# A change to a kernel

A Trainium2 kernel in raw Bass. Each change is traced through the code before it is run; then its result is given, and at the end why.

## The inputs

From the reference program:

~~~python
D_MODEL = 1024
BATCH = 1
SEQ = 512
DEPTH = 1
N_HEADS = 8
HEAD_DIM = 64
ATTN_WIDTH = N_HEADS * HEAD_DIM
KV_RANK = 128
IDX_HEADS = 8
IDX_DIM = 64
TOPK_MAX = 256
Q_BLOCK = 128
CHUNK = 128
GMLP_GROUPS = 4
GMLP_GROUP_DIM = 128
GMLP_WIDTH = GMLP_GROUPS * GMLP_GROUP_DIM
NUM_BUCKETS = 32
MAX_DISTANCE = 128
N_GROUPS = 4
EXPERTS_PER_GROUP = 8
N_EXPERTS = N_GROUPS * EXPERTS_PER_GROUP
TOP_K_INNER = 2
D_FF_EXPERT = 256
EPS = 1e-6
IN_SIZES = (ATTN_WIDTH, KV_RANK, IDX_HEADS * IDX_DIM, IDX_DIM, IDX_HEADS, GMLP_WIDTH, GMLP_WIDTH, D_MODEL, D_MODEL)
IN_COLS = ATTN_WIDTH + KV_RANK + IDX_HEADS * IDX_DIM + IDX_DIM + IDX_HEADS + 2 * GMLP_WIDTH + 2 * D_MODEL
DEPTH_2 = 2
N_HEADS_2 = 16
ATTN_WIDTH_2 = N_HEADS_2 * HEAD_DIM
DILATED_PATTERNS = ((128, 1), (512, 4), (2048, 16))
N_GROUPS_2 = len(DILATED_PATTERNS)
FOX_Q_BLOCK = 128
ROT_DIM = HEAD_DIM // 4
ROPE_THETA = 500000.0
D_FF = -(-8 * D_MODEL // (3 * 256)) * 256
RMS_EPS = 1e-6
NEG_INF = -1e30
def setup_inputs(seed=0):
    out = dict(first_inputs(seed))
    for name, value in second_inputs(seed + 1).items():
        if name != "x":
            out[name + "_2"] = value
    return out
def setup_inputs(seed=0):
    import zlib
    import numpy as np
    out = dict(_drawn_inputs(seed))
    spreads = {}
    factors = {'kv_norm_g': 4.367,
     'ln_v_g': 8.0,
     'ln_v_b': 5.228,
     'b_spatial': 8.0,
     'norm1_g': 3.17,
     'router_expert_b': 2.69,
     'final_norm_g': 4.301,
     'a_norm_2': 8.0,
     'b_norm_2': 6.675,
     'final_norm_2': 7.146,
     'ffn_norm_2': 5.805}
    for name, (base, spread) in spreads.items():
        noise = np.random.default_rng([zlib.crc32(name.encode()), seed]).standard_normal(out[name].shape)
        drawn = base * np.exp(spread * noise) if base else spread * noise
        out[name] = __import__('jax').numpy.asarray(drawn.astype(out[name].dtype))
    for name, factor in factors.items():
        out[name] = (out[name] * factor).astype(out[name].dtype)
    return out
~~~

## The kernel

This version passes the check below. Parts that the changes do not touch are left out, as marked.

~~~python
import concourse.bass as bass
from concourse import mybir
from contextlib import ExitStack
F32 = mybir.dt.float32
F32R = mybir.dt.float32r
I32 = mybir.dt.int32
ALU = mybir.AluOpType
ACT = mybir.ActivationFunctionType
AXX = mybir.AxisListType.X
P = 128
T = 512
NT = T // P
D = 1024
KD = D // P
HALF = 512
HH = 8
DH = 64
NE = 32
NG = 4
EPG = NE // NG
FE = 256
# ... lines 22 to 26 left out
SCALE = DH ** -0.5
# ... lines 28 to 47 left out
B_PROJ = 17
B_WOUT = 21
B_DIL = 25
B_AOUT = 61
B_FFN = [65, 115]
B_FOX = 99
B_BOUT = 111
N_BLOCKS = 149
# ... lines 56 to 61 stand in the diff
    def at(name, kb, shape, dt=F32):
        return nc.alloc_sbuf_tensor_at(name, shape, dt, offset=int((kb + 16) * 1024))
    X = at("X", 1, [P, NT, D])
# ... lines 65 to 76 left out
    causal_r = small("causal_r", [P, P], F32R)
# ... lines 78 to 93 left out
    rsum = small("rsum", [P, 32])
    rinv = small("rinv", [P, 32])
# ... lines 96 to 105 left out
    h_high = at("h_high", 77, [P, KD, T], F32R)
    h_low = at("h_low", 93, [P, KD, T], F32R)
    AR = 109
    xn = at("xn", AR + 80, [P, NT, D])
# ... lines 110 to 112 left out
    PT = at("PT", AR + 94, [P, 2, T])
# ... lines 114 to 130 left out
    sc = at("sc", AR + 88, [P, 3, T])
# ... lines 132 to 177 left out
    qk = at("qk", AR, [P, 8, HALF])
    dqT = at("dqT", AR + 16, [P, 4, T])
    dkT = at("dkT", AR + 24, [P, 4, T])
    o_st = at("o_st", AR + 32, [P, NT, HALF])
    dV = at("dV", AR + 64, [P, 2, NT, HALF])
    rot = at("rot", AR + 40, [P, 4, 8, 8, 8])
    dsc = at("dsc", AR + 48, [P, 3, T])
    dPT = at("dPT", AR + 54, [P, 3, T])
    og = at("og", AR, [P, NT, 2, D])
    act_high = at("act_high", AR, [P, 8, T], F32R)
# ... lines 188 to 202 stand in the diff
    fz = at("fz", AR + 93.75, [P, NT, 16])
    fm = at("fm", AR + 94, [P, NT, 16])
    fe = at("fe", AR + 94.25, [P, NT, 16])
    c_tok = at("c_tok", AR + 94.5, [P, NT, 16])
    cT = at("cT", AR + 94.75, [16, T])
    d_band = nc.dram_tensor("d_band", [HH, P * BAND], F32, kind="Internal").ap()
    d_rows = nc.dram_tensor("d_rows", [2 * T, D], F32, kind="Internal").ap()
    d_y = nc.dram_tensor("d_y", [2 * T, D], F32, kind="Internal").ap()
    d_o = nc.dram_tensor("d_o", [2, T, D], F32, kind="Internal").ap()
    d_c = nc.dram_tensor("d_c", [16, T], F32, kind="Internal").ap()
    d_lse = nc.dram_tensor("d_lse", [3, T, 16], F32, kind="Internal").ap()
    bank = [ctx.enter_context(nc.psum_tensor(f"bank{i}", [P, 512], F32)) for i in range(8)]
    G = bank[0:4]
# ... lines 216 to 234 left out
    block_used = sem("block_used")
# ... lines 236 to 270 left out
    at_scores = sem("at_scores")
    at_read = sem("at_read")
    at_max = sem("at_max")
    at_prob = sem("at_prob")
    at_turned = sem("at_turned")
    at_copied = sem("at_copied")
    at_out = sem("at_out")
    at_done = sem("at_done")
# ... lines 279 to 363 left out
    fo_row = sem("fo_row")
    fo_row_stored = sem("fo_row_stored")
    fo_ncb = sem("fo_ncb")
    masks_made = sem("masks_made")
    ix_masked = sem("ix_masked")
    fo_out = sem("fo_out")
    fo_evac = sem("fo_evac")
    bo_out = sem("bo_out")
    bo_free = sem("bo_free")
# ... lines 373 to 381 left out
        return t[:, slot, :].rearrange("p (k n) -> p k n", k=k)
    TWO_NORMS = [(0, 0), (0, 1), (1, 0), (0, 2), (1, 1), (0, 3), (1, 2), (1, 3)]
    def first_head(q, heads):
# ... lines 385 to 393 stand in the diff
        return t[:, chunk, tile:T:NT]
    @block.sync
    def _(sp):
# ... lines 397 to 403 left out
        def load_wide(n, w, k0, col):
            dst = shaped(raw, n % 2, 4)
            load(n, n % 2, [(dst[:, 2 * i:2 * i + 2, :],
                             by_k(w)[:, k0 + 2 * i:k0 + 2 * i + 2, col:col + 512]) for i in range(2)])
        def load_tall(n, w, col):
            dst = shaped(raw, n % 2, 8)
            load(n, n % 2, [(dst[:, 4 * i:4 * i + 4, :],
                             by_k(w)[:, 4 * i:4 * i + 4, col:col + 256]) for i in range(2)])
        w_in = a["w_in"][0]
        for t in range(NT):
            sp.dma_start(X[:, t, :], a["x"][0, t * P:(t + 1) * P, :]).then_inc(tile_loaded[t], 16)
        sp.dma_start(cst[:, :], a["table"]).then_inc(cst_loaded, 16)
        sp.dma_start(ws_raw[:, :, :], a["w_spatial"][0].rearrange("g i j -> i g j")).then_inc(ws_loaded, 16)
        dst = shaped(raw, 0, 8)
# ... lines 418 to 420 left out
        for dst, src in ((onehot[:, :], a["buckets"]), (relb[:, :], a["rel_bias"])):
            sp.dma_start(dst, src).then_inc(band_vec_loaded, 16)
        for dst, src in ((lng[:, :], a["ln_v_g"]), (lnb[:, :], a["ln_v_b"])):
            sp.dma_start(dst, src.partition_broadcast(P)).then_inc(ln_loaded, 16)
# ... lines 425 to 436 left out
        sp.dma_start(bs_b[:, :, :].rearrange("p g i -> p (g i)"),
                     a["b_spatial"][0].rearrange("g i -> (g i)").partition_broadcast(P)).then_inc(bs_loaded, 16)
# ... lines 439 to 457 left out
        for half in range(2):
# ... lines 459 to 550 left out
        def ffn_loads(l):
            w_gu, w_dn = by_k(a["ffn_w_gu_2"][l]), a["ffn_w_down_2"][l]
            for r, chunks in enumerate(FF_ROUNDS):
# ... lines 554 to 561 left out
                for half in range(2):
                    for i in range(2):
                        n = n0 + chunks + 2 * half + i
                        k0, kn = FF_CHUNK[r] + 4 * i, min(4, chunks - 4 * i)
                        dst = shaped(raw, n % 2, 4)
                        src = by_k(w_dn)
                        load(n, n % 2, [(dst[:, k:k + kn // 2, :],
                                         src[:, k0 + k:k0 + k + kn // 2, 512 * half:512 * half + 512])
# ... lines 570 to 600 stand in the diff
            sp.wait_ge(nm_rows, 7 * NT + t + 1)
            sp.dma_start(a["out"][0, t * P:(t + 1) * P, :], xn[:, t, :]).then_inc(out_stored, 16)
        sp.wait_ge(out_stored, 16 * NT)
    @block.tensor
    def _(pe):
        def phase_mark():
            pe.drain().then_inc(phase_done, 1)
        def phase_end(k):
            phase_mark()
            pe.wait_ge(phase_done, 3 * k)
        def pass3(out, sta, mov, start, stop):
            pe.matmul(out, sta[0], mov[0], start=start, stop=False)
            pe.matmul(out, sta[0], mov[1], start=False, stop=False)
            return pe.matmul(out, sta[1], mov[0], start=False, stop=stop)
# ... lines 615 to 624 left out
        def weights(slot, k):
            return shaped(w_high, slot, k), shaped(w_low, slot, k)
        def block_ready(n):
            pe.wait_ge(low_done, n + 1)
# ... lines 629 to 637 left out
        def turn_norm(r, product):
            pe.wait_ge(nm_rows, NT * (r + 1))
            first = chunk[0]
            for c in range(KD + 2):
                if c >= 2:
                    pe.wait_ge(turn_free, first + c - 1)
# ... lines 644 to 646 left out
        def by_rows(n, mov_k, act, k0, kn, outs, free, done, start, stop, order=0):
            block_ready(n)
            wh, wl = weights(n % 2, mov_k)
# ... lines 650 to 662 left out
        hh = (h_high, h_low)
# ... lines 664 to 668 left out
        def tall(n, j0, before=None):
            block_ready(n)
            wh, wl = weights(n % 2, 8)
# ... lines 672 to 682 left out
        wh, wl = weights(0, 8)
# ... lines 684 to 707 left out
        for kh in range(2):
# ... lines 709 to 713 left out
        for qt in range(1, NT):
            for h in range(HH):
# ... lines 716 to 718 left out
                pe.matmul(SB[unit % 2][:, 0:(qt + 1) * P], qiT[rows, h // 2, qt * P:(qt + 1) * P],
                          kiT[rows, 0:(qt + 1) * P], start=True, stop=True).then_inc(ix_scores, 1)
# ... lines 721 to 723 left out
        with pe.Fori(0, 2) as it:
            for c in range(2):
                n = B_GATES + c
                pe.wait_ge(low_done, 2 * it + n + 1)
                wh, wl = weights(n % 2, 8)
                for m in range(2):
                    j = 20 + 2 * c + m
                    pe.wait_ge(in_evac, 4 * it + j - 7)
                    for k in range(KD):
                        cc = slice(m * P, (m + 1) * P)
# ... lines 734 to 748 left out
                                 start=True, stop=True)
            last.then_inc(gm_out, 1)
        for t in range(NT):
# ... lines 752 to 762 stand in the diff
                pe.matmul(S3[u % deep][:, 0:(qt + 1) * P], q_[rows, h // 2, qt * P:(qt + 1) * P],
                          k_[rows, h // 2, 0:(qt + 1) * P], start=True, stop=False)
                cols, adds = mask(qt, h)
                pe.matmul(S3[u % deep][:, cols], ident_r[:, :], adds, start=False, stop=True).then_inc(at_scores, 1)
            def turn_probs(u):
# ... lines 768 to 786 stand in the diff
                if u + deep < units:
                    scores(u + deep)
                if u >= 1:
                    times_values(u - 1)
# ... lines 791 to 800 stand in the diff
        def late_gate(i, k):
            j, n = 28 + i, B_GATES + 4 + i // 2
            if k == 0 and i % 2 == 0:
                block_ready(n)
            if k == 0 and i >= 2:
                pe.wait_ge(in_evac, j - 5)
            wh, wl = weights(n % 2, 8)
            cc = slice((i % 2) * P, (i % 2 + 1) * P)
            last = pass3(G[2 + i % 2][:, :], (wh[:, k, cc], wl[:, k, cc]),
                         (h_high[:, k, :], h_low[:, k, :]), k == 0, k == KD - 1)
            if k == KD - 1:
                last.then_inc(in_out, 1)
        def picked(qt, h):
            if h == 0:
                pe.wait_ge(ix_masked, qt + 1)
# ... lines 816 to 818 left out
        pe.wait_ge(at_done, NT)
        pe.wait_ge(at_copied, 32)
# ... lines 821 to 825 left out
        for b in range(4):
            block_ready(B_PROJ + b)
            wh, wl = weights((B_PROJ + b) % 2, 4)
            src0 = 0 if b % 2 == 0 else 4
            for m in range(4):
                if b:
                    pe.wait_ge(pj_free, 4 * (b - 1) + m + 1)
                for k in range(4):
                    cc = slice(m * P, (m + 1) * P)
# ... lines 835 to 838 left out
        def rows_out(n0, act, out, free, before=None):
# ... lines 840 to 1038 left out
        def swiglu(l):
            for r, chunks in enumerate(FF_ROUNDS):
# ... lines 1041 to 1045 left out
                def first_block(k):
# ... lines 1047 to 1050 left out
                    wh, wl = weights(n0 % 2, 8)
                    for m in range(2):
                        cc = slice(m * P, (m + 1) * P)
# ... lines 1054 to 1057 left out
                def up(i, peeled):
                    for c in range(1 if peeled else 0, 2):
                        pe.wait_ge(low_done, n0 + c + 1 + 2 * i)
                        wh, wl = weights((n0 + c) % 2, 8)
                        if not peeled or f0:
                            pe.wait_ge(ff_mul, f0 + c - 1 + 2 * i)
                        for m in range(2):
                            cc = slice(m * P, (m + 1) * P)
# ... lines 1066 to 1078 left out
                for half in range(2):
                    outs = bank[4:8] if half == 0 else bank[0:4]
                    for i in range(2):
                        n = n0 + chunks + 2 * half + i
                        kn = min(4, chunks - 4 * i)
                        if half == 0:
                            pe.wait_ge(ff_low, f0 + 4 * i + kn)
# ... lines 1086 to 1088 left out
        def first_fox(k):
            if k == 0:
                block_ready(B_FOX)
            wh, wl = weights(B_FOX % 2, 8)
            for m in range(2):
                cc = slice(m * P, (m + 1) * P)
                last = pass3(G[2 + m][:, :], (wh[:, k, cc], wl[:, k, cc]), (h_high[:, k, :], h_low[:, k, :]),
                             k == 0, k == KD - 1)
                if k == KD - 1:
                    last.then_inc(fo_out, 1)
        turn_norm(5, first_fox)
        pe.wait_ge(fo_lowd, 1)
        for t in range(NT):
# ... lines 1102 to 1176 stand in the diff
    @block.scalar
    def _(act):
        def phase_mark():
            act.drain().then_inc(phase_done, 1)
        def phase_end(k):
            phase_mark()
            act.wait_ge(phase_done, 3 * k)
        def split_high(n, slot, uses):
            act.wait_ge(raw_loaded[slot], 32 * uses)
            act.activation(w_high[:, slot, :], raw[:, slot, :], ACT.Copy).then_inc(high_done, 1)
        def ahead(n):
            if n + 2 < N_BLOCKS:
                split_high(n + 2, n % 2, (n + 2) // 2 + 1)
        halves = [0]
        def half_read():
            halves[0] += 1
            act.wait_ge(block_used, halves[0])
        def norm_tile(q, t, ready, count):
            act.wait_ge(ready, count)
            act.activation(xn[:, t, :], X[:, t, :], ACT.Square, accum_out=ss[:, t:t + 1]).then_inc(nm_squares, 1)
            act.wait_ge(nm_mean, q + 1)
            act.activation(rms[:, t:t + 1], msq[:, t:t + 1], ACT.Sqrt).then_inc(nm_root, 1)
        chunk = [0]
        def turned_high(dst, scale=None):
            m = chunk[0]
            chunk[0] += 1
            act.wait_ge(turned, m + 1)
            kw = {} if scale is None else {"scale": scale}
            act.activation(dst, TB[m % 2][:, :], ACT.Copy, **kw).then_inc(turn_high, 1)
# ... lines 1206 to 1210 left out
        for dst, v in vecs:
# ... lines 1212 to 1246 left out
        for qt in range(1, NT):
# ... lines 1248 to 1270 left out
        for m in range(4):
            act.wait_ge(kv_out, m + 1)
            act.activation(KT[:, m, :], G[m][:, :], ACT.Copy).then_inc(kv_copied, 1)
        phase_end(1)
# ... lines 1275 to 1306 stand in the diff
        for m in range(4):
            turned_high(h_high[:, m, :])
        phase_end(2)
        for b in range(4):
            act.wait_ge(pj_out, 4 * (b + 1))
            ahead(B_PROJ + b)
            if b % 2:
                for m in range(4):
                    c = 4 * (b // 2) + m
                    act.wait_ge(pj_sum, c + 1)
                    act.activation(merged_high[:, c, :], gates[:, c, :], ACT.Copy).then_inc(pj_high, 1)
# ... lines 1318 to 1334 left out
        act.activation(rt_split[:, :, 0:36], rt_raw[:, :, :], ACT.Copy).then_inc(rt_high_done, 1)
# ... lines 1336 to 1344 left out
        def up_part(ring, b, q):
            act.activation(up_high[:, b, :, FE * q:FE * q + FE], ring[:, q, :].rearrange("p (k n) -> p k n", k=KD),
                           ACT.Copy).then_inc(m_high, 1)
# ... lines 1348 to 1401 left out
        def empty_group(v, i):
            kind, t = divmod(i, NT)
# ... lines 1404 to 1417 left out
        for v in range(6):
# ... lines 1419 to 1423 left out
            units = NT * per_tile
            def copy(u):
                act.wait_ge(at_turned, unit0 + u + 1)
                act.activation(dPT[:, u % 3, :], TB[u % 2][:, :], ACT.Copy).then_inc(at_copied, 1)
# ... lines 1428 to 1451 left out
            act.wait_ge(at_prob, unit0 + units)
            if v:
                act.wait_ge(dl_lse_stored, 16 * v)
            act.activation(lse[:, :, :], rsum[:, :].rearrange("p (t h) -> p t h", h=HH), ACT.Ln).then_inc(dl_ln, 1)
# ... lines 1456 to 1463 left out
        def swiglu(l):
            for r, chunks in enumerate(FF_ROUNDS):
                n0 = B_FFN[l] + FF_BLOCK[r]
                f0 = 22 * l + FF_CHUNK[r]
                with act.Fori(0, chunks // 2) as i:
                    for c in range(2):
# ... lines 1470 to 1474 left out
                        act.activation(act_high[:, bass.ds(c + 2 * i, 1), :],
                                       gu[:, c, :].rearrange("p (o n) -> p o n", o=1), ACT.Copy).then_inc(ff_high, 1)
                for half in range(2):
                    n = n0 + chunks + 2 * half
                    half_read()
                    ahead(n)
                    if r == 2 and half:
                        for t in range(NT):
                            norm_tile(NT * (5 + 2 * l) + t, t, ff_down_free, (3 * l + r) * 8 + 4 + t + 1)
                    act.wait_ge(ff_down_out, (3 * l + r) * 8 + 4 * (half + 1))
                    ahead(n + 1)
        turned_norm(3)
        swiglu(0)
        phase_end(11)
# ... lines 1489 to 1538 stand in the diff
        phase_end(14)
    @block.vector
    def _(dve):
        def phase_mark():
            dve.drain().then_inc(phase_done, 1)
        def phase_end(k):
            phase_mark()
            dve.wait_ge(phase_done, 3 * k)
        steps = [0]
        def step(ins):
            steps[0] += 1
            ins.then_inc(dve_step, 1)
            dve.wait_ge(dve_step, steps[0])
        def mul(out, x, y):
            return dve.tensor_tensor(out=out, in0=x, in1=y, op=ALU.mult)
        def add(out, x, y):
            return dve.tensor_tensor(out=out, in0=x, in1=y, op=ALU.add)
# ... lines 1556 to 1559 left out
        def turned_low(dst, high, scale=None):
            m = chunk[0]
            chunk[0] += 1
            highs[0] += 1
            dve.wait_ge(turn_high, highs[0])
            if scale is None:
                last = sub(dst, TB[m % 2][:, :], high.bitcast(F32))
            else:
                last = dve.scalar_tensor_tensor(out=dst, in0=TB[m % 2][:, :], scalar=scale,
                                                in1=high.bitcast(F32), op0=ALU.mult, op1=ALU.subtract)
            last.then_inc(turn_free, 1)
# ... lines 1571 to 1575 left out
        def norm_tile(q, t, dst, wide=None, turned=False):
            dve.wait_ge(nm_squares, q + 1)
            dve.tensor_scalar(msq[:, t:t + 1], ss[:, t:t + 1], 1.0 / D, EPS, ALU.mult, ALU.add).then_inc(nm_mean, 1)
            dve.wait_ge(nm_root, q + 1)
            step(dve.reciprocal(rstd[:, t:t + 1], rms[:, t:t + 1]))
            if wide is None:
                last = dve.tensor_scalar(dst[:, t, :], X[:, t, :], rstd[:, t:t + 1], None, ALU.mult)
            elif turned:
                last = dve.scalar_tensor_tensor(out=dst[:, t, :].rearrange("p (k q) -> p q k", k=KD),
                                                in0=X[:, t, :].rearrange("p (q k) -> p q k", k=KD),
                                                scalar=rstd[:, t:t + 1],
                                                in1=wide[:, :].rearrange("p (q k) -> p q k", k=KD),
                                                op0=ALU.mult, op1=ALU.mult)
            else:
                last = dve.scalar_tensor_tensor(out=dst[:, t, :], in0=X[:, t, :], scalar=rstd[:, t:t + 1],
                                                in1=wide[:, :], op0=ALU.mult, op1=ALU.mult)
            last.then_inc(nm_rows, 1)
# ... lines 1593 to 1641 left out
        for qt in range(1, NT):
# ... lines 1643 to 1657 left out
        for qt in range(1, NT):
# ... lines 1659 to 1672 left out
        dve.tensor_scalar(msq[:, :], ss[:, :], 1.0 / HALF, EPS, ALU.mult, ALU.add).then_inc(ln_var, 1)
# ... lines 1674 to 1681 left out
        phase_end(1)
        dve.wait_ge(bs_loaded, 16)
        for g in range(4):
            dve.wait_ge(gm_out, g + 1)
            add(sc[:, 0, :].rearrange("p (c i) -> p c i", c=NT), G[g][:, :].rearrange("p (c i) -> p c i", c=NT),
# ... lines 1687 to 1702 stand in the diff
                    dve.wait_ge(at_turned, base + u - 2)
                dve.tensor_tensor_reduce(sc_[:, u % 3, 0:k], S3[u % deep][:, 0:k], bias(t, h, k), 1.0, -TAKEN,
# ... lines 1705 to 1715 stand in the diff
        step(dve.tensor_copy(h_high[:, 4:8, :], uT[:, :, :]))
        sub(h_low[:, 4:8, :], uT[:, :, :], h_high[:, 4:8, :].bitcast(F32)).then_inc(g_done, 1)
        for m in range(4):
            turned_low(h_low[:, m, :], h_high[:, m, :])
        phase_end(2)
        for b in range(4):
            for m in range(4):
# ... lines 1723 to 1725 left out
                mul(g, G[m][:, :], g).then_inc(pj_free, 1)
# ... lines 1727 to 1732 left out
        def onto_x(out, free, r, wide=None):
            for half in range(2):
                for t in range(NT):
                    dve.wait_ge(out, 4 * half + t + 1)
# ... lines 1737 to 1766 left out
        groups = logit[:, :, 0:NG]
# ... lines 1768 to 1777 left out
        step(dve.scalar_tensor_tensor(out=el2[:, :, :], in0=oh[:, 0, :, :], scalar=NEG, in1=el[:, :, :],
                                      op0=ALU.mult, op1=ALU.add))
# ... lines 1780 to 1813 left out
        ends, starts = scan[:, cur, :], scan[:, 1 - cur, :]
        step(sub(starts, ends, ntile[:, :]))
        slots = cst[:, C_SLOT:C_SLOT + NE]
        step(dve.scalar_tensor_tensor(out=starts, in0=starts, scalar=float(NE - 1), in1=slots,
                                      op0=ALU.add, op1=ALU.subtract))
        over, cut, own = rv[:, 0:2, :], rv[:, 3:5, :], rv[:, 6:8, :]
# ... lines 1820 to 1831 left out
        step(dve.scalar_tensor_tensor(out=row_of[:, :, :], in0=cut, scalar=float(-R), in1=posf[:, :, :],
                                      op0=ALU.mult, op1=ALU.add))
# ... lines 1834 to 1844 left out
        step(dve.tensor_tensor(out=slotf[:, :, :], in0=ends[0:1, :].unsqueeze(1).broadcast_to([1, SLOTS - NE, NE]),
                               in1=cst[0:1, C_SLOT:C_SLOT + SLOTS - NE].unsqueeze(2).broadcast_to([1, SLOTS - NE, NE]),
                               op=ALU.is_le))
# ... lines 1848 to 2001 left out
        step(dve.tensor_tensor(out=lmax[:, :, :], in0=lse3[:, 0], in1=lse3[:, 1], op=ALU.max))
        step(dve.tensor_tensor(out=lmax[:, :, :], in0=lmax[:, :, :], in1=lse3[:, 2], op=ALU.max))
# ... lines 2004 to 2028 left out
        def swiglu(l):
            for r, chunks in enumerate(FF_ROUNDS):
                f0 = 22 * l + FF_CHUNK[r]
                with dve.Fori(0, chunks // 2) as i:
                    for c in range(2):
                        f = f0 + c + 2 * i
                        dve.wait_ge(ff_silu, f + 1)
                        mul(gu[:, c, :], silu[:, c, :], G[2 * c + 1][:, :]).then_inc(ff_mul, 1)
# ... lines 2037 to 2039 left out
                for half in range(2):
                    outs = bank[4:8] if half == 0 else bank[0:4]
                    for t in range(NT):
                        dve.wait_ge(ff_down_out, (3 * l + r) * 8 + 4 * half + t + 1)
# ... lines 2044 to 2057 left out
        step(add(fz[:, :, :], z[:, :, 0:16], fb[:, :].unsqueeze(1).broadcast_to([P, NT, 16])))
# ... lines 2059 to 2061 left out
        dve.wait_ge(fo_l, 1)
        dve.scalar_tensor_tensor(out=fz[:, :, :], in0=fz[:, :, :], scalar=0.0, in1=fe[:, :, :],
                                 op0=ALU.min, op1=ALU.subtract).then_inc(fo_f, 1)
        dve.wait_ge(fo_c, 1)
# ... lines 2066 to 2094 stand in the diff
        phase_end(14)
    @block.gpsimd
    def _(pool):
# ... lines 2098 to 2127 left out
        def step(j, b):
            pool.wait_ge(m_turned, j + 1)
            gather(j + 2, b, 2 * j + 1)
            pool.wait_ge(m_y, j - 1)
            scatter(j - 3, 1 - b, 2 * j + 2)
# ... lines 2133 to 2150 left out
        for v in range(6):
            hf, g = divmod(v, 3)
# ... lines 2153 to 2158 left out
            heads = slice(HH * hf, HH * hf + HH)
# ... lines 2160 to 2222 left out
~~~

## The check

Each version is built for the chip and then run in the instruction-level simulator with its race detector on. The run must end, and the outputs must be finite and agree with the reference within bounds. A version can fail by a data race, a semaphore race, a deadlock, NaN or inf, wrong values, a read of memory that it has not written, or a refusal by the build. The simulator fills memory that was never written with NaN and refuses most reads of bytes that still belong to an earlier tile. The race detector takes semaphore waits and drains, with what follows from them, as order. Queue order serves between TensorE's matmuls and transposes, except in the row-tile case below; on another engine it does not order a compute instruction's write after an earlier compute instruction's read, whatever the distance. It also counts as data races, when nothing orders them, two engines on one PSUM bank and 32-partition quadrant, reads included; two matmuls from different row tiles of one tiling mode into one bank and quadrant; and two Pool instructions in which different Q7 cores both read or both write the same 16 partitions, the cores being counted from each operand's start partition. A wait on an engine's compute instruction covers its earlier compute instructions. Most reads of SBUF or PSUM bytes last written under another tensor's name are refused, padding included.

## Change 1, to the kernel above

~~~diff
--- before.py
+++ after.py
@@ -56,6 +56,7 @@
 FF_ROUNDS = [8, 8, 6]
 FF_CHUNK = [0, 8, 16]
 FF_BLOCK = [0, 12, 24]
+QUAD = 4
 NORM_IN, NORM_MOE, NORM_A, NORM_F0, NORM_B, NORM_F1 = range(6)
 def two_blocks_kernel(nc, a):
     ctx = ExitStack()
@@ -188,15 +189,15 @@
     act_low = at("act_low", AR + 16, [P, 8, T], F32R)
     silu = at("silu", AR + 32, [P, 2, T])
     gu = at("gu", AR + 36, [P, 2, T])
-    fqT = [at("fqT0", AR, [P, 4, T]), at("fqT1", AR + 40, [P, 4, T])]
-    fkT = [at("fkT0", AR + 8, [P, 4, T]), at("fkT1", AR + 48, [P, 4, T])]
-    fV = [at("fV0", AR + 16, [P, NT, HALF]), at("fV1", AR + 56, [P, NT, HALF])]
-    ncb = at("ncb", AR + 24, [P, HH, T])
-    ncb1 = [at("ncb1a", AR + 64, [P, 4, T]), at("ncb1b", AR, [P, 4, T])]
-    o_high, o_low = h_high, h_low
-    fo_tok = at("fo_tok", AR + 72, [P, NT, HALF])
-    fsc = at("fsc", AR + 80, [P, 3, T])
-    fPT = at("fPT", AR + 86, [P, 2, T])
+    fqT = [at("fqT0", AR, [P, 2, T]), at("fqT1", AR + 12, [P, 2, T])]
+    fkT = [at("fkT0", AR + 4, [P, 2, T]), at("fkT1", AR + 16, [P, 2, T])]
+    fV = [at("fV0", AR + 8, [P, NT, QUAD * DH]), at("fV1", AR + 20, [P, NT, QUAD * DH])]
+    ncb = [at("ncb0", AR + 24, [P, QUAD, T]), at("ncb1", AR + 32, [P, QUAD, T])]
+    o_high = at("o_high", AR + 40, [P, KD, T], F32R)
+    o_low = at("o_low", AR + 56, [P, KD, T], F32R)
+    fo_tok = at("fo_tok", AR + 72, [P, NT, QUAD * DH])
+    fsc = at("fsc", AR + 76, [P, 3, T])
+    fPT = at("fPT", AR + 82, [P, 2, T])
     fw_raw = at("fw_raw", AR + 24, [P, KD, 16])
     fw_split = at("fw_split", AR + 24.5, [P, KD, 32], F32R)
     fb = at("fb", AR + 25.5, [P, 16])
@@ -385,9 +386,20 @@
         return q if heads == 4 else 4 * (q // 2) + q % 2
     def units_after(v):
         return [1, 1, 1, 2, 1, 1, 1, 2, 1, 1, 1, 3] if v % 3 == 0 else [1, 0, 0, 2, 0, 0, 1, 2, 0, 0, 0, 2]
-    GATE_STEPS, FOX_STEPS, OUT_STEPS = 2, 3, 1
-    def groups_after(steps, each, groups, units=32):
-        return [[i for i in range(groups) if (each * (i + 1) - 1) // steps == u] for u in range(units)]
+    GATE_STEPS = [2] * 32
+    FOX_STEPS = [4] * 8 + [3] * 8
+    OUT_STEPS = [3] * 8 + [2] * 8
+    GATE_ENDS = [KD * (i + 1) for i in range(8)]
+    FOX_ENDS = [KD * (i + 1) for i in range(8)]
+    OUT_ENDS = [4 * (i + 1) for i in range(8)] + [32 + 2 * (i + 1) for i in range(8)]
+    def groups_after(steps, ends):
+        done = [sum(steps[:u + 1]) for u in range(len(steps))] + [max(ends)]
+        return [[i for i, e in enumerate(ends) if (done[u - 1] if u else 0) < e <= done[u]] for u in range(len(done))]
+    OUT_LAST = [(0, 0), (1, 0), (0, 1), (1, 1), (0, 2), (0, 3), (1, 2), (1, 3)]
+    def out_group(g):
+        if g < 16:
+            return (g // 4 % 2, g % 4, 0, 4) if g < 8 else (g // 4 % 2, g % 4, 4, 2)
+        return OUT_LAST[g - 16] + (6, 2)
     def tokens(t, chunk, tile, order):
         if order == 0:
             return t[:, chunk, tile * P:(tile + 1) * P]
@@ -570,31 +582,32 @@
                                         for k in (0, kn // 2)])
         ffn_loads(0)
         w_b = a["b_w_in_2"][0]
-        for i in range(2):
-            load_tall(B_FOX + i, w_b, 256 * i)
+        def fox_load(r, kind):
+            load_tall(B_FOX + 3 * r + kind, w_b, kind * D + 256 * r)
+        def decay_rows(r):
+            sp.dma_start(ncb[r % 2][:, :, :], d_c[QUAD * r:QUAD * r + QUAD, :].partition_broadcast(P)).then_inc(fo_ncb, 16)
+            sp.wait_ge(fo_ncb, 16 * (r + 1))
+        fox_load(0, 0)
+        fox_load(0, 1)
         sp.wait_ge(phase_done, 3 * 11)
         sp.dma_start(fw_raw[:, :, :], by_k(w_b)[:, :, 3 * D:3 * D + 16]).then_inc(fo_loaded, 16)
         sp.dma_start(fb[:, :], a["b_f_2"][0].partition_broadcast(P)).then_inc(fo_loaded, 16)
-        for hf in range(2):
-            for kind in range(0 if hf else 1, 2):
-                for i in range(2):
-                    load_tall(B_FOX + 6 * hf + 2 * kind + i, w_b, kind * D + hf * HALF + 256 * i)
-            if hf == 0:
-                sp.wait_ge(fo_row, 1)
-                sp.dma_start(d_c, cT[:, :]).then_inc(fo_row_stored, 16)
-                sp.wait_ge(fo_row_stored, 16)
-                sp.dma_start(ncb[:, :, :], d_c[0:HH, :].partition_broadcast(P)).then_inc(fo_ncb, 16)
-                sp.wait_ge(fo_ncb, 16)
-                sp.dma_start(ncb1[0][:, :, :], d_c[HH:HH + 4, :].partition_broadcast(P)).then_inc(fo_ncb, 16)
-            for i in range(2):
-                load_wide(B_FOX + 6 * hf + 4 + i, w_b, 4 * i, 2 * D + hf * HALF)
+        fox_load(0, 2)
+        sp.wait_ge(fo_row, 1)
+        sp.dma_start(d_c, cT[:, :]).then_inc(fo_row_stored, 16)
+        sp.wait_ge(fo_row_stored, 16)
+        decay_rows(0)
+        decay_rows(1)
+        for r in range(1, 4):
+            fox_load(r, 0)
+            if r > 1:
+                sp.wait_ge(at_max, 96 + 16 * (r - 1))
+                decay_rows(r)
+            fox_load(r, 1)
+            fox_load(r, 2)
         for kh in range(2):
             for half in range(2):
                 load_wide(B_BOUT + 2 * kh + half, a["b_w_out_2"][0], 4 * kh, 512 * half)
-            if kh == 0:
-                sp.wait_ge(at_scores, 96 + 32)
-                sp.wait_ge(fo_ncb, 32)
-                sp.dma_start(ncb1[1][:, :, :], d_c[HH + 4:2 * HH, :].partition_broadcast(P)).then_inc(fo_ncb, 16)
         ffn_loads(1)
         sp.dma_start(gw2[:, :], a["final_norm_2"].partition_broadcast(P)).then_inc(gw2_loaded, 16)
         for t in range(NT):
@@ -752,11 +765,11 @@
             pe.wait_ge(gm_free, t + 1)
             pe.matmul(G[t][:, :], ckvT[:, t * P:(t + 1) * P], w_uv[:, :], start=True, stop=True)\
               .then_inc(kv_out, 1)
-        def attend(base, tile0, q_, k_, v_, sc_, pt_, mask, steps, each):
+        def attend(base, tile0, q_, k_, v_, sc_, pt_, mask, steps, each, heads=HH):
             deep = 2
-            units = NT * HH
+            units = NT * heads
             def scores(u):
-                qt, h = divmod(u, HH)
+                qt, h = divmod(u, heads)
                 if u >= deep:
                     pe.wait_ge(at_max, base + u - deep + 1)
                 rows = slice(DH * (h % 2), DH * (h % 2) + DH)
@@ -768,19 +781,19 @@
                 pe.wait_ge(at_prob, base + u + 1)
                 if u >= deep:
                     pe.wait_ge(at_copied, base + u - deep + 1)
-                for kt in range(u // HH + 1):
+                for kt in range(u // heads + 1):
                     last = pe.transpose(T3[u % deep][:, kt * P:(kt + 1) * P],
                                         sc_[:, u % 3, kt * P:(kt + 1) * P], ident)
                 last.then_inc(at_turned, 1)
             def times_values(u):
-                qt, h = divmod(u, HH)
+                qt, h = divmod(u, heads)
                 pe.wait_ge(at_copied, base + u + 1)
                 if h == 0 and qt >= 2:
                     pe.wait_ge(at_done, tile0 + qt - 1)
                 for kt in range(qt + 1):
                     last = pe.matmul(G[qt % 2][:, h * DH:(h + 1) * DH], pt_[:, u % deep, kt * P:(kt + 1) * P],
                                      v_[:, kt, h * DH:(h + 1) * DH], start=(kt == 0), stop=(kt == qt))
-                if h == HH - 1:
+                if h == heads - 1:
                     last.then_inc(at_out, 1)
             def unit(u):
                 turn_probs(u)
@@ -791,10 +804,12 @@
             for u in range(deep):
                 scores(u)
             for u in range(units):
-                for step in steps[each * u:each * u + each]:
+                first = sum(each[:u])
+                for step in steps[first:first + each[u]]:
                     step()
                 unit(u)
             times_values(units - 1)
+            return steps[sum(each):]
         pe.wait_ge(kv_copied, 8)
         pe.wait_ge(turn_free, chunk[0])
         pe.wait_ge(masks_made, 1)
@@ -1102,75 +1117,77 @@
             for k in range(KD):
                 last = narrow(SB[0][:, t * 32:(t + 1) * 32], [tokens(x, k, t, 0) for x in hh], fw_split, 16, k)
         last.then_inc(fo_logit, 1)
+        def project_fox(r, i, k):
+            kind, m = (i // 2, i % 2) if i < 4 else (2, i - 4)
+            j, n = 8 * r + i, B_FOX + 3 * r + kind
+            if k == 0 and j >= 2:
+                pe.wait_ge(fo_evac, j - 1)
+            if k == 0 and m == 0:
+                block_ready(n)
+            wh, wl = weights(n % 2, 8)
+            if kind < 2:
+                cc = slice(m * P, (m + 1) * P)
+                last = pass3(G[2 + j % 2][:, :], (wh[:, k, cc], wl[:, k, cc]),
+                             (h_high[:, k, :], h_low[:, k, :]), k == 0, k == KD - 1)
+            else:
+                last = pass3(G[2 + j % 2][:, 0:QUAD * DH], [tokens(x, k, m, 0) for x in hh],
+                             (wh[:, k, :], wl[:, k, :]), k == 0, k == KD - 1)
+            if k == KD - 1:
+                last.then_inc(fo_out, 1)
+        def out_fox(g, i):
+            half, t, k0, kn = out_group(g)
+            n = B_BOUT + 2 * (k0 // 4) + half
+            if i == 0:
+                block_ready(n)
+                if g >= 2:
+                    pe.wait_ge(bo_free, g - 1)
+            wh, wl = weights(n % 2, 4)
+            last = pass3(G[2 + g % 2][:, :], [tokens(x, k0 + i, t, 0) for x in (o_high, o_low)],
+                         (wh[:, (k0 + i) % 4, :], wl[:, (k0 + i) % 4, :]), i == 0, i == kn - 1)
+            if i == kn - 1:
+                last.then_inc(bo_out, 1)
+        def diagonal(qt, h):
+            return slice(qt * P, (qt + 1) * P), causal_r[:, :]
+        for k in range(KD):
+            project_fox(0, 2, k)
         pe.wait_ge(fo_f, 1)
         for t in range(NT):
             for q in range(t + 1):
                 last = pe.matmul(SB[1][:, t * 16:(t + 1) * 16], ones if q < t else cst[:, C_TRI:C_TRI + P],
                                  fz[:, q, :], start=(q == 0), stop=(q == t))
         last.then_inc(fo_c, 1)
+        for k in range(KD):
+            project_fox(0, 3, k)
         pe.wait_ge(fo_ct, 1)
         for t in range(NT):
             last = pe.transpose(SB[0][0:16, t * P:(t + 1) * P], c_tok[:, t, :], ident)
         last.then_inc(fo_sel, 1)
-        def project_fox(hf, i, k):
-            kind, m = divmod(i, 4)
-            j, n = 12 * hf + i, B_FOX + 6 * hf + 2 * kind
-            out = G[2 + j % 2]
-            if k == 0 and j >= 2:
-                pe.wait_ge(fo_evac, j - 1)
-            if kind < 2:
-                if k == 0 and m % 2 == 0:
-                    block_ready(n + m // 2)
-                wh, wl = weights((n + m // 2) % 2, 8)
-                cc = slice((m % 2) * P, (m % 2 + 1) * P)
-                last = pass3(out[:, :], (wh[:, k, cc], wl[:, k, cc]),
-                             (h_high[:, k, :], h_low[:, k, :]), k == 0, k == KD - 1)
-            else:
-                kh = k // 4
-                if k % 4 == 0 and m == 0:
-                    block_ready(n + kh)
-                wh, wl = weights((n + kh) % 2, 4)
-                last = pass3(out[:, :], [tokens(x, k, m, 0) for x in hh],
-                             (wh[:, k % 4, :], wl[:, k % 4, :]), k == 0, k == KD - 1)
-                if k == 3 and m == NT - 1:
-                    last.then_inc(block_used, 1)
-            if k == KD - 1:
-                last.then_inc(fo_out, 1)
-        def out_fox(i, k):
-            b, t = divmod(i, NT)
-            n, kh = B_BOUT + b, b // 2
-            if k == 0 and t == 0:
-                block_ready(n)
-            if k == 0 and i >= 2:
-                pe.wait_ge(bo_free, i - 1)
-            wh, wl = weights(n % 2, 4)
-            last = pass3(G[2 + i % 2][:, :], [tokens(x, 4 * kh + k, t, 0) for x in (o_high, o_low)],
-                         (wh[:, k, :], wl[:, k, :]), k == 0, k == 3)
-            if k == 3:
-                last.then_inc(bo_out, 1)
-        def diagonal(qt, h):
-            return slice(qt * P, (qt + 1) * P), causal_r[:, :]
-        for i in range(2, 12):
+        for i in range(4, 8):
             for k in range(KD):
                 project_fox(0, i, k)
-        for hf in range(2):
-            pe.wait_ge(fo_evac, 12 * (hf + 1))
+        pe.wait_ge(fo_row, 1)
+        for r in range(4):
+            pe.wait_ge(fo_evac, 8 * (r + 1))
             pe.wait_ge(turn_free, chunk[0])
-            if hf:
-                attend(96 + 32, 28 + NT, fqT[1], fkT[1], fV[1], fsc, fPT, diagonal,
-                       [lambda i=i, k=k: out_fox(i, k) for i in range(8) for k in range(4)], OUT_STEPS)
+            if r < 3:
+                steps = [lambda i=i, k=k: project_fox(r + 1, i, k) for i in range(8) for k in range(KD)]
             else:
-                attend(96, 28, fqT[0], fkT[0], fV[0], fsc, fPT, diagonal,
-                       [lambda i=i, k=k: project_fox(1, i, k) for i in range(12) for k in range(KD)], FOX_STEPS)
-            pe.wait_ge(at_done, 28 + NT * (hf + 1))
-            pe.wait_ge(at_copied, 96 + 32 * (hf + 1))
-            for m in range(4):
+                steps = [lambda g=g, i=i: out_fox(g, i) for g in range(16) for i in range(out_group(g)[3])]
+            rest = attend(96 + 16 * r, 28 + NT * r, fqT[r % 2], fkT[r % 2], fV[r % 2], fsc, fPT, diagonal,
+                          steps, FOX_STEPS if r < 3 else OUT_STEPS, QUAD)
+            for step in rest[:len(rest) // 2] if r == 3 else rest:
+                step()
+            pe.wait_ge(at_done, 28 + NT * (r + 1))
+            pe.wait_ge(at_copied, 96 + 16 * (r + 1))
+            for m in range(2):
                 turn([fo_tok[:, t, m * P:(m + 1) * P] for t in range(NT)])
+        for step in rest[len(rest) // 2:]:
+            step()
         pe.wait_ge(turn_free, chunk[0])
-        phase_end(12)
-        for i in range(8, 16):
-            for k in range(4):
-                out_fox(i, k)
+        for g in range(16, 24):
+            for i in range(2):
+                out_fox(g, i)
+        phase_mark()
         phase_end(13)
         swiglu(1)
         phase_end(14)
@@ -1275,32 +1292,35 @@
         for t in range(NT):
             act.wait_ge(kv_out, 5 + t)
             act.activation(V[:, t, :], G[t][:, :], ACT.Copy).then_inc(kv_copied, 1)
-        def attend(base, sc_, pt_, groups, empty, blocks):
+        def attend(base, sc_, pt_, groups, empty, blocks, heads=HH):
             deep = 2
             def copy(u):
-                k = (u // HH + 1) * P
+                k = (u // heads + 1) * P
                 act.wait_ge(at_turned, base + u + 1)
                 act.activation(pt_[:, u % deep, 0:k], T3[u % deep][:, 0:k], ACT.Copy).then_inc(at_copied, 1)
             def unit(u):
-                k = (u // HH + 1) * P
+                k = (u // heads + 1) * P
                 act.wait_ge(at_max, base + u + 1)
                 act.activation(sc_[:, u % 3, 0:k], sc_[:, u % 3, 0:k], ACT.Exp, bias=nmx[:, u:u + 1], scale=-1.0,
                                accum_out=rsum[:, u:u + 1]).then_inc(at_prob, 1)
                 if u:
                     copy(u - 1)
-            for u in range(NT * HH):
+            for u in range(NT * heads):
                 unit(u)
                 for i in groups[u]:
                     empty(i)
                     blocks(i)
-            copy(NT * HH - 1)
+            copy(NT * heads - 1)
+            for i in groups[NT * heads]:
+                empty(i)
+                blocks(i)
         def take_gate(i):
             act.wait_ge(in_out, 28 + i + 1)
             act.activation(gates[:, 8 + i, :], G[2 + i % 2][:, :], ACT.Copy).then_inc(in_evac, 1)
         def gate_blocks(i):
             if i % 2:
                 ahead(B_GATES + 4 + i // 2)
-        attend(0, sc, PT, groups_after(GATE_STEPS, KD, 8), take_gate, gate_blocks)
+        attend(0, sc, PT, groups_after(GATE_STEPS, GATE_ENDS), take_gate, gate_blocks)
         act.wait_ge(in_evac, 32)
         for i in range(0, 8, 4):
             act.activation(gates[:, 8 + i:12 + i, :], gates[:, 8 + i:12 + i, :], ACT.Sigmoid)
@@ -1489,50 +1509,50 @@
         act.wait_ge(fo_loaded, 32)
         act.activation(fw_split[:, :, 0:16], fw_raw[:, :, :], ACT.Copy).then_inc(fo_high, 1)
         turned_norm(4)
+        def empty_fox(r, i):
+            kind, m = (i // 2, i % 2) if i < 4 else (2, i - 4)
+            j = 8 * r + i
+            act.wait_ge(fo_out, j + 1)
+            dst = [fqT, fkT, fV][kind][r % 2][:, m, :]
+            if kind == 0:
+                act.activation(dst, G[2 + j % 2][:, :], ACT.Copy, scale=-SCALE).then_inc(fo_evac, 1)
+            elif kind == 1:
+                act.activation(dst, G[2 + j % 2][:, :], ACT.Copy).then_inc(fo_evac, 1)
+            else:
+                act.activation(dst, G[2 + j % 2][:, 0:QUAD * DH], ACT.Copy).then_inc(fo_evac, 1)
+        def fox_blocks(r, i):
+            if i in (1, 3, 7):
+                ahead(B_FOX + 3 * r + min(i // 2, 2))
+        def out_ahead(g):
+            if g in (3, 7):
+                act.wait_ge(bo_out, g + 1)
+                ahead(B_BOUT + g // 4)
+        for i in range(2):
+            empty_fox(0, i)
+            fox_blocks(0, i)
         act.wait_ge(fo_e_in, 1)
         act.activation(fe[:, :, :], fm[:, :, :], ACT.Exp).then_inc(fo_e, 1)
         act.wait_ge(fo_e, 1)
         act.activation(fe[:, :, :], fe[:, :, :], ACT.Ln, bias=ones_col[:, :]).then_inc(fo_l, 1)
-        def empty_fox(hf, i):
-            kind, m = divmod(i, 4)
-            j, n = 12 * hf + i, B_FOX + 6 * hf + 2 * kind
-            if kind == 2 and m == NT - 1:
-                half_read()
-                ahead(n)
-            act.wait_ge(fo_out, j + 1)
-            dst = [fqT, fkT, fV][kind][hf][:, m, :]
-            if kind == 0:
-                act.activation(dst, G[2 + j % 2][:, :], ACT.Copy, scale=-SCALE).then_inc(fo_evac, 1)
-            else:
-                act.activation(dst, G[2 + j % 2][:, :], ACT.Copy).then_inc(fo_evac, 1)
-        def fox_blocks(hf, i):
-            kind, m = divmod(i, 4)
-            n = B_FOX + 6 * hf + 2 * kind
-            if kind < 2 and m == 1:
-                ahead(n)
-            if m == 3:
-                ahead(n + 1)
-        def out_ahead(i):
-            if i % NT == NT - 1:
-                act.wait_ge(bo_out, i + 1)
-                ahead(B_BOUT + i // NT)
-        for i in range(12):
+        for i in range(2, 8):
             empty_fox(0, i)
             fox_blocks(0, i)
-        for hf in range(2):
-            if hf:
-                attend(96 + 32, fsc, fPT, groups_after(OUT_STEPS, 4, 8), lambda i: None, out_ahead)
+        for r in range(4):
+            if r < 3:
+                attend(96 + 16 * r, fsc, fPT, groups_after(FOX_STEPS, FOX_ENDS), lambda i: empty_fox(r + 1, i),
+                       lambda i: fox_blocks(r + 1, i), QUAD)
             else:
-                attend(96, fsc, fPT, groups_after(FOX_STEPS, KD, 12), lambda i: empty_fox(1, i),
-                       lambda i: fox_blocks(1, i))
-            for m in range(4):
-                turned_high(o_high[:, 4 * hf + m, :])
-        phase_end(12)
-        for i in range(8, 15):
-            out_ahead(i)
-        for t in range(NT):
-            norm_tile(6 * NT + t, t, bo_free, 12 + t + 1)
-        out_ahead(15)
+                attend(96 + 16 * r, fsc, fPT, groups_after(OUT_STEPS, OUT_ENDS), lambda g: None, out_ahead, QUAD)
+            for m in range(2):
+                turned_high(o_high[:, 2 * r + m, :])
+        phase_mark()
+        for t in range(NT):
+            if t == 2:
+                act.wait_ge(bo_out, 16 + 6)
+                ahead(B_BOUT + 2)
+            norm_tile(6 * NT + t, t, bo_free, 16 + OUT_LAST.index((1, t)) + 1)
+        act.wait_ge(bo_out, 24)
+        ahead(B_BOUT + 3)
         phase_end(13)
         turned_norm(5)
         swiglu(1)
@@ -1687,16 +1707,16 @@
                 bs_b[:, g, :].unsqueeze(1).broadcast_to([P, NT, P])).then_inc(gm_free, 1)
             dve.wait_ge(gm_free, g + 1)
             step(mul(uT[:, g, :], sc[:, 0, :], uT[:, g, :]))
-        def attend(base, tile0, sc_, bias, out, groups=None, between=None):
+        def attend(base, tile0, sc_, bias, out, groups=None, between=None, heads=HH):
             deep = 2
             def tile_end(t):
                 dve.wait_ge(at_out, tile0 + t + 1)
-                step(dve.reciprocal(rinv[:, HH * t:HH * t + HH], rsum[:, HH * t:HH * t + HH]))
-                mul(out[:, t, :].rearrange("p (h d) -> p h d", h=HH),
-                    G[t % 2][:, :].rearrange("p (h d) -> p h d", h=HH),
-                    rinv[:, HH * t:HH * t + HH].unsqueeze(2).broadcast_to([P, HH, DH])).then_inc(at_done, 1)
+                step(dve.reciprocal(rinv[:, heads * t:heads * t + heads], rsum[:, heads * t:heads * t + heads]))
+                mul(out[:, t, :].rearrange("p (h d) -> p h d", h=heads),
+                    G[t % 2][:, 0:heads * DH].rearrange("p (h d) -> p h d", h=heads),
+                    rinv[:, heads * t:heads * t + heads].unsqueeze(2).broadcast_to([P, heads, DH])).then_inc(at_done, 1)
             def unit(u):
-                t, h = divmod(u, HH)
+                t, h = divmod(u, heads)
                 k = (t + 1) * P
                 dve.wait_ge(at_scores, base + u + 1)
                 if u >= 3:
@@ -1705,11 +1725,13 @@
                                          ALU.add, ALU.min, nmx[:, u:u + 1]).then_inc(at_max, 1)
                 if h == 1 and t:
                     tile_end(t - 1)
-            for u in range(NT * HH):
+            for u in range(NT * heads):
                 unit(u)
                 for i in groups[u] if groups else ():
                     between(i)
             tile_end(NT - 1)
+            for i in groups[NT * heads] if groups else ():
+                between(i)
         dve.wait_ge(toep_loaded, 16 * HH)
         attend(0, 0, sc, lambda t, h, k: toep[:, h, T - k:T], o_tok)
         dve.wait_ge(in_out, 36)
@@ -2066,29 +2088,30 @@
         dve.tensor_copy(c_tok[:, :, :], SB[1][:, 0:64].rearrange("p (t h) -> p t h", h=16)).then_inc(fo_ct, 1)
         dve.wait_ge(fo_sel, 1)
         dve.tensor_copy(cT[:, :], SB[0][0:16, :]).then_inc(fo_row, 1)
-        def add_fox(i):
-            b, t = divmod(i, NT)
-            dve.wait_ge(bo_out, i + 1)
-            x = X[:, t, 512 * (b % 2):512 * (b % 2) + 512]
-            if i >= 8:
-                dve.wait_ge(bo_free, i - 7)
-            add(x, G[2 + i % 2][:, :], x).then_inc(bo_free, 1)
-        for hf in range(2):
-            def decay(t, h, k, hf=hf):
-                if t == 0 and h in (0, 4):
-                    dve.wait_ge(fo_ncb, 16 if hf == 0 else 32 if h == 0 else 48)
-                return (ncb[:, h, 0:k] if hf == 0 else ncb1[h // 4][:, h % 4, 0:k])
-            if hf:
-                attend(96 + 32, 28 + NT, fsc, decay, fo_tok, groups_after(OUT_STEPS, 4, 8), add_fox)
+        def add_fox(g):
+            half, t, _, _ = out_group(g)
+            dve.wait_ge(bo_out, g + 1)
+            x = X[:, t, 512 * half:512 * half + 512]
+            if g >= 8:
+                dve.wait_ge(bo_free, g - 7 if g < 16 else 8 + 4 * half + t + 1)
+            add(x, G[2 + g % 2][:, :], x).then_inc(bo_free, 1)
+        for r in range(4):
+            def decay(t, h, k):
+                if t == 0 and h == 0:
+                    dve.wait_ge(fo_ncb, 16 * (r + 1))
+                return ncb[r % 2][:, h, 0:k]
+            if r < 3:
+                attend(96 + 16 * r, 28 + NT * r, fsc, decay, fo_tok, None, None, QUAD)
             else:
-                attend(96, 28, fsc, decay, fo_tok)
-            for m in range(4):
-                turned_low(o_low[:, 4 * hf + m, :], o_high[:, 4 * hf + m, :])
-        phase_end(12)
-        for i in range(8, 16):
-            add_fox(i)
-            if i >= 12:
-                norm_tile(6 * NT + i - 12, i - 12, xn)
+                attend(96 + 16 * r, 28 + NT * r, fsc, decay, fo_tok, groups_after(OUT_STEPS, OUT_ENDS), add_fox, QUAD)
+            for m in range(2):
+                turned_low(o_low[:, 2 * r + m, :], o_high[:, 2 * r + m, :])
+        phase_mark()
+        for g in range(16, 24):
+            add_fox(g)
+            half, t, _, _ = out_group(g)
+            if half:
+                norm_tile(6 * NT + t, t, xn)
         phase_end(13)
         turned_norm(5)
         swiglu(1)
~~~

### Trace

1. Hunks in order.
- `QUAD = 4`; new places for `fqT`, `fkT`, `fV`, `ncb`, `fsc`, `fPT`; `fo_tok` is narrower in the same place; `o_high`/`o_low` get their own bytes at AR+40 and AR+56 instead of aliasing `h_high`/`h_low`.
- `groups_after` takes step lists and end lists, and returns one extra trailing list; `OUT_LAST`, `out_group` are new.
- SP: twelve `load_tall` blocks ordered 3r+kind, `decay_rows(r)`, waits on `at_max`.
- PE: `attend` takes `heads` and a list `each`, and returns leftover steps; fox runs four rounds; output projection has 24 groups; `phase_end(12)` becomes `phase_mark()`.
- ACT and DVE: the same rounds; `half_read` leaves the fox part; the last norm is spread over `OUT_LAST`.

2. Do the bytes overlap? `fqT0` AR+0..4, `fkT0` 4..8, `fV0` 8..12, parity 1 at 12..24, `ncb0` 24..32, `ncb1` 32..40, `o_high` 40..56, `o_low` 56..72, `fo_tok` 72..76, `fsc` 76..82, `fPT` 82..86. The live set is disjoint. `fw_raw`, `fw_split`, `fb` (24..25.5 and up) lie under `ncb0`. Its DMA follows `sp.wait_ge(fo_row, 1)`, which lies behind `fo_logit`, `fo_f`, `fo_ct` and `fo_sel`, so their readers are past. `xn` (80..96) was turned before attention, and `silu`/`gu` end at phase 11.

3. `groups_after` for the gates: steps 2 each, done = 2,4,…,64,64. Group 0 (end 8) falls at u=3, as (8-1)//2 did; group 7 at u=31; list 32 is empty. The old schedule is kept. The PE call lies in left-out lines and passes `GATE_STEPS` if unchanged.
Fox: done = 4,…,32,35,…,56,64. Ends 8..32 fall at u=1,3,5,7; 40 at u=10, 48 at u=13, 56 at u=15, 64 in list 16. Out: done 3..24, 26..40, 48; groups 12..15 fall in list 16.

4. Can SP and ACT lock each other? SP loads 99, 100, then after phase 11 block 101. ACT's `fox_blocks(0, 1)` splits 101. PE computes i=2 with block 100 (split by `ahead(98)` in the FFN), waits `fo_f`, does `fo_c`, i=3, then `fo_sel`, with no need of 101. ACT evacuates i=0,1 before waiting `fo_e_in`, so `fo_evac` 1 and 2 arrive. After i=3 ACT splits 102, loaded after `fo_row` and `decay_rows(1)`; the `fo_row` chain needs only PE up to `fo_sel`, already issued. It runs.

5. Round r=0: SP queues 102, 103, 104, then 105, then stops at `at_max` 96+16=112 before 106. ACT's i=1 splits 104 (u=3), i=3 splits 105 (u=7), both loaded before the stop. i=7 splits 106, but only in list 16, after all sixteen Exp units and `copy(15)`; DVE reaches 112 without that split. Round 1: 107 and 108 load before the wait for 128, and the split of 109 is again in list 16. Round 2 needs 110, 111, 112, with no later stop. No cycle.

6. Does `decay_rows(2)` overwrite rows in use? It targets `ncb[0]`; 112 means all sixteen r=0 `tensor_tensor_reduce` reads finished. Row 3 waits 128, the end of r=1, for `ncb[1]`. Each DMA is followed by its own full wait on SP, so `fo_ncb` at 16*(r+1) never mixes two DMAs, and partial counts, which the Trainium skill warns of under "DMA: Bandwidth & Descriptors", do not arise.

7. PE in r<3: i=6 starts at step 48 (u=13) and needs `fo_evac` for i=4, taken at u=10. i=7 is steps 56..63, all in `rest`, and needs i=5, taken at u=13. The next round waits `fo_evac` 8*(r+2). Banks `G[2]`,`G[3]` alternate under `fo_evac`; `G[0]`,`G[1]` carry values under `at_done`. `scores` at r=0 may reuse the banks of `SB`; `fo_row` and `fo_ct` precede, so DVE has left both. The aliases of `S3`/`T3`/`TB` are left out, but the waits `turn_free`, `at_done`, `at_copied` cover every reader between rounds.

8. Does reuse of `nmx`, `rsum`, `rinv` columns 0..15 race? Queue order does not save a DVE rewrite after a read. PE waits `at_done` 28+4(r+1) (the `mul` reading `rinv`) and `at_copied` before next-round `scores`; DVE's first write waits `at_scores`. So `rinv` and `nmx` rewrites, and `fsc` slots 0..2, are ordered. ACT's `rsum` write waits `at_max`, after DVE's stepped reciprocal. `fo_tok` is rewritten after `turned_low`, itself behind the transposes. `fqT[0]` rewritten in r=1 waits `fo_out`, behind r=0's PE reads.

9. Round r=3: groups 0..7 read chunks 0..3, groups 8..15 chunks 4,5, all turned by then. `out_ahead(3)` at u=5 splits 113 after four groups of block 111; PE issues step 15 at u=5, ahead of unit 5. g=7 at u=11 frees 112 for 114. Group 8 (steps 32,33, u=12) finds 113. Rest: groups 12,13 need `bo_free` 11 and 12, given by adds 10 and 11 at u=14,15. DVE then does `tile_end(3)` before list 16, so `at_done` 44 arrives. Groups 14,15 come after two turns, and DVE adds 12..15 before `turned_low`. Would PE's two turns block on `turn_free`? The body of `turn` is left out; `turn_norm` shows a two-deep rule, which two turns satisfy since earlier chunks were freed.

10. Tail: g=16..23 read chunks 6,7 after `turn_free`. `add_fox(g)` waits `8 + 4*half + t + 1`: for g=17, (1,0), 13, the add of g=12, the last writer of that tile half. For g=8..15, g-7 is the add of g-8. Order holds. Half 0 ends at index 5, so `bo_out` 22 frees block 113; 24 frees 114. ACT's `norm_tile` counts: 18, 20, 23, 24; the other half of each tile comes earlier in `OUT_LAST`. PE g=21 needs only `bo_free` 20, available before norm 2, so ACT's wait at t=2 ends.

11. `norm_tile` writes `xn[:, 0]` at AR+80..84, on `fsc` slot 2 and `fPT` slot 0, with no phase 12 barrier. ACT waits `bo_free` 18, which follows `bo_out` 18 on PE, after all transposes and value products; DVE's accesses are earlier in its own stream, and ACT's own writes returned through `at_prob` and `at_copied`. Ordered.

12. Removed waits: `block_used` loses two increments and `half_read` two reads, so FFN counts still meet. The marks keep `phase_done`: 39 needs all three engines' thirteenth mark. A wait on 36 in unseen lines cannot be judged; no printed line has one. `fV` evacuation reads 256 columns that the matmul wrote; the `[P,8,256]` moving slices fit one bank, within the 512-column rule of "TensorE: Matmul & The Clock Gate".

13. Columns `kind*D + 256*r`, rows `d_c[4r:4r+4]`, and chunks 2r+m agree with heads 4r..4r+3, so values should match. The riskiest new access is the early `xn` write over `fsc`/`fPT`, closed by `norm_tile(6 * NT + t, t, bo_free, ...)`. No fault is found; the forecast is a pass, with the unseen `turn` and Pool lines as the remaining doubt.

Verdict before the run: it passes the check (chance of passing: 86 in 100).

### Result

The version passed the check. It also gave the right result on a Trainium2 chip.

## Why change 1 passed

A near version deadlocked:

~~~text
DeadlockException: Deadlock detected!
simulate(): machine quiescent with 21 timeline(s) still parked — deadlock:
  core 0 I-13091: parked on SemWait { wait: SyncWait { sync_type: semaphore, id: 247, ant_name: Some("bo_out"), wait_mode: sem_ge_imm, wait_value: Some(22), wait_reg: None }, receive_overhead_ns: 4 }
  core 0 I-15879: parked on SemWait { wait: SyncWait { sync_type: semaphore, id: 115, ant_name: Some("nm_squares"), wait_mode: sem_ge_imm, wait_value: Some(25), wait_reg: None }, receive_overhead_ns: 7 }
[cut]
~~~

From that version to this one:

~~~diff
--- before.py
+++ after.py
@@ -1547,7 +1547,8 @@
                 turned_high(o_high[:, 2 * r + m, :])
         phase_mark()
-        act.wait_ge(bo_out, 16 + 6)
-        ahead(B_BOUT + 2)
-        for t in range(NT):
+        for t in range(NT):
+            if t == 2:
+                act.wait_ge(bo_out, 16 + 6)
+                ahead(B_BOUT + 2)
             norm_tile(6 * NT + t, t, bo_free, 16 + OUT_LAST.index((1, t)) + 1)
         act.wait_ge(bo_out, 24)
~~~

The easiest place to break was the tail. On ACT, `act.wait_ge(bo_out, 16 + 6)` guards `ahead(B_BOUT + 2)`, while PE, DVE and ACT wait on one another.

By the code, the 22nd `bo_out` comes from g=21. PE starts it only after `bo_free` 20, the add of g=19. DVE adds g=16 and g=17, then stops in `norm_tile(6 * NT + t, t, xn)` for `nm_squares` 25, which ACT's tile 0 gives.

In the near version ACT waited for `bo_out` 22 before any tile. DVE stood at `bo_free` 18, and PE likely stood at g=20, which needs 19. The message prints two of the 21 parked timelines: `bo_out` at 22 and `nm_squares` at 25. That is this cycle, though PE's wait is not among the printed ones.

Here `if t == 2:` puts the wait after tiles 0 and 1. Their squares need only `bo_free` 18 and 20. DVE can then add g=18 and g=19, `bo_free` reaches 20, PE finishes g=21, and ACT's wait ends. DVE's wait for tile 2, `nm_squares` 27, comes after the add of g=22. PE's g=22 and g=23 use block 114, which `ahead(B_BOUT + 1)` had already split. The deciding rule, that a wait needs an increment not placed behind itself, comes from the code.

The trace in hindsight. Step 10 decided it: "PE g=21 needs only `bo_free` 20, available before norm 2, so ACT's wait at t=2 ends" is the property that the near version lacked. Its tile counts 18, 20, 23 and 24 recount correctly.

Step 3 (PE's gate call), step 7 (aliases of `S3`, `T3`, `TB`), step 9 (the body of `turn`) and step 12 (an unseen wait on `phase_done` 36) rested on left-out lines, as they said. The pass settles that none of these fails in this version under the check. The chip result was also right.

To carry over. When a barrier is removed and per-tile norms are interleaved with the last output groups, trace each wait placed before the norm loop back to its increment, and check that this increment does not itself need a norm tile that comes after the wait.
